# A change to a kernel

A Trainium2 kernel in raw Bass. Each change is traced through the code before it is run; then its result is given, and at the end why.

## The inputs

From the reference program:

~~~python
D_MODEL = 1024
BATCH = 1
SEQ = 1024
DEPTH = 1
DEC_BATCH = 8
DEC_SEQ = 1
PAST_LEN = 1024
PAGE_SIZE = 128
HEAD_DIM = 64
A_HEADS = 8
A_KV_HEADS = 4
A_GROUP = A_HEADS // A_KV_HEADS
D_ATTN = A_HEADS * HEAD_DIM
IDX_HEADS = 8
IDX_DIM = 64
TOPK_MAX = 256
Q_BLOCK = 128
N_BUCKETS = 32
MAX_DISTANCE = 128
H_HEADS = 8
H_KEY = 64
H_VAL = 64
D_HKEY = H_HEADS * H_KEY
D_HGRN = H_HEADS * H_VAL
HG_CHUNK = 64
D_MIX = D_ATTN + D_HGRN
EPS = 1e-6
SPLIT_WIDTHS = (D_ATTN, A_KV_HEADS * HEAD_DIM, A_KV_HEADS * HEAD_DIM, D_ATTN,
                IDX_HEADS * IDX_DIM, IDX_HEADS, IDX_DIM,
                D_HKEY, D_HKEY, D_HGRN, D_HGRN)
D_IN = sum(SPLIT_WIDTHS)
kernel_name = 'hymba_dsa_hgrn2_step'
F32 = jnp.float32
_drawn_inputs = setup_inputs
def setup_inputs(seed: int = 0) -> dict:
    key = jax.random.key(seed)
    ks = jax.random.split(key, 16)
    n_pages = PAST_LEN // PAGE_SIZE
    n_pool = (DEC_BATCH * n_pages * 5) // 4
    nrm = jax.random.normal
    page_table = jax.random.permutation(ks[0], n_pool)[:DEC_BATCH * n_pages]
    page_table = page_table.reshape(DEC_BATCH, n_pages).astype(jnp.int32)
    return {
        'x_prompt': nrm(ks[1], (BATCH, SEQ, D_MODEL), F32),
        'x_sample': nrm(ks[2], (DEC_BATCH, DEC_SEQ, D_MODEL), F32),
        'cache_k': nrm(ks[3], (DEPTH, n_pool, PAGE_SIZE, A_KV_HEADS, HEAD_DIM), F32),
        'cache_v': nrm(ks[4], (DEPTH, n_pool, PAGE_SIZE, A_KV_HEADS, HEAD_DIM), F32),
        'cache_ik': nrm(ks[5], (DEPTH, n_pool, PAGE_SIZE, IDX_DIM), F32),
        'state_hgrn': 0.5 * nrm(ks[6], (DEPTH, DEC_BATCH, H_HEADS, H_KEY, H_VAL), F32),
        'page_table': page_table,
        'rel_bias': 0.5 * nrm(ks[7], (N_BUCKETS, A_HEADS), F32),
        'ln_g': 1.0 + 0.1 * nrm(ks[8], (DEPTH, D_MODEL), F32),
        'w_in': nrm(ks[9], (DEPTH, D_MODEL, D_IN), F32) * D_MODEL ** -0.5,
        'q_norm_g': 1.0 + 0.1 * nrm(ks[10], (DEPTH, HEAD_DIM), F32),
        'k_norm_g': 1.0 + 0.1 * nrm(ks[11], (DEPTH, HEAD_DIM), F32),
        'hgrn_lb': nrm(ks[12], (DEPTH + 1, D_HKEY), F32),
        'hgrn_norm_g': 1.0 + 0.1 * nrm(ks[13], (DEPTH, H_VAL), F32),
        'w_out': nrm(ks[14], (DEPTH, D_MIX, D_MODEL), F32) * D_MIX ** -0.5,
    }
def setup_inputs(seed=0):
    import zlib
    import numpy as np
    out = dict(_drawn_inputs(seed))
    spreads = {}
    factors = {'rel_bias': 3.125, 'q_norm_g': 8.0}
    for name, (base, spread) in spreads.items():
        noise = np.random.default_rng([zlib.crc32(name.encode()), seed]).standard_normal(out[name].shape)
        drawn = base * np.exp(spread * noise) if base else spread * noise
        out[name] = __import__('jax').numpy.asarray(drawn.astype(out[name].dtype))
    for name, factor in factors.items():
        out[name] = (out[name] * factor).astype(out[name].dtype)
    return out
~~~

## The kernel

This version passes the check below. Parts that the changes do not touch are left out, as marked.

~~~python
import numpy as np
import concourse.bass as bass
from concourse import mybir
from contextlib import ExitStack
F32 = mybir.dt.float32
F32R = mybir.dt.float32r
BF16 = mybir.dt.bfloat16
F16 = mybir.dt.float16
I32 = mybir.dt.int32
ACT = mybir.ActivationFunctionType
ALU = mybir.AluOpType
AX = mybir.AxisListType
P = 128
D = 1024
KC = D // P
T = 1024
NT = T // P
SB = 8
TT = T + SB
PAST = 1024
NPG = PAST // P
NPOOL = 80
HD = 64
AH, KVH, IH, HH = 8, 4, 8, 8
NG = HH // 2
SUB = 32
NSUB = P // SUB
TOPK = 256
EPS = 1e-6
NEG = -1e30
UNSEEN = -3e38
UW = 256
NEAR = 2 * P
NCONST_ = 17 * 16
UL = 383
ROUNDS = 31
BR = SB * AH
def rows(i):
    return P if i < NT else SB
CHUNKS = [(0, 384), (384, 384), (768, 264)]
UNITS = [("iq", 0), ("iq", 1), ("ix", 0), ("hg", 0), ("hv", 0), ("hv", 1),
         ("hg", 1), ("gh", 0), ("k", 0), ("hg", 2), ("gh", 1), ("q", 0),
         ("hg", 3), ("ga", 0), ("q", 1), ("ga", 1), ("v", 0)]
NU = len(UNITS)
NUO = D // UW
UIX = UNITS.index(("ix", 0))
XW = IH + HD
def width(u):
    return XW if u == UIX else UW
def jobs(u):
# ... lines 51 to 56 stand in the diff
JOB0 = [0]
for _u in range(NU + NUO):
    JOB0.append(JOB0[-1] + len(jobs(_u)))
PJ = 4
STAGED = ("v", "gh", "ga", "q", "k")
HGU = [UNITS.index(("hg", j)) for j in range(NG)]
STG_UNITS = [u for u in range(NU) if UNITS[u][0] in STAGED]
# ... lines 64 to 71 left out
def hymba_step(nc, x_prompt, x_sample, w_main, w_ix, cache_kt, cache_v, cache_ikt, state, pages,
# ... lines 73 to 75 left out
    with ExitStack() as ctx:
        cur = [16512]
# ... lines 78 to 81 left out
        def sb(name, shape, dt=F32):
            off = cur[0]
            cur[0] += (size(shape, dt) + 31) // 32 * 32
            assert cur[0] <= 229344, (name, cur[0])
            return at(name, shape, dt, off)
        def over(start, *parts):
            out = []
            for name, shape, dt in parts:
                out.append(at(name, shape, dt, start))
                start += (size(shape, dt) + 31) // 32 * 32
            out.append(start)
            return out
        def sem(name):
            return ctx.enter_context(nc.semaphore(name))
        def ge(eng, s, v):
            if v > 0:
                eng.wait_ge(s, v)
        IDN = sb("ident", [P])
# ... lines 100 to 105 left out
        IW = sb("index_weight", [NT + 1, IH])
        STAT = sb("x_stats", [4, NT + 1])
# ... lines 108 to 114 left out
        IKNEW = sb("ik_new", [4])
        BITF = sb("bit_value", [ROUNDS])
        BITI = sb("bit", [ROUNDS], I32)
        CNT = sb("count", [7])
        NEED = sb("need", [7])
        U = sb("bits_so_far", [7], I32)
# ... lines 121 to 127 stand in the diff
        E8H = sb("head_select", [BR])
        HM = sb("head_mask", [2 * SB])
        E8B = sb("row_select_b", [BR], BF16)
        IWC = sb("index_weight_col", [1])
        WSEL = sb("index_weight_sel", [SB])
        HMT = sb("head_mask_tmp", [SB])
        MX = sb("row_max", [8])
# ... lines 135 to 146 stand in the diff
        QS, KA, KB, _ = over(XR0, ("qT_stack", [AH, T], F32R), ("kT_high_low", [KVH, T], F32R),
                             ("kT_low_high", [KVH, T], F32R))
        KS_, VS_, _ = over(XR0, ("keys_T", [2, 2, PAST], F32), ("values", [2, NPG, UW], F32))
        WR = sb("w_raw", [2, 4, UW])
# ... lines 151 to 157 stand in the diff
        S0 = cur[0]
        SC = sb("scores", [SCW])
        SCS = sb("scores_sample", [PAST + 32])
        R0_ = cur[0]
        RB = sb("relu", [2, T])
        XB, _e = over(S0, ("x_rows", [6, D], F32))
# ... lines 164 to 166 left out
        FB, QB, _ = over(R0_, ("decay_log", [T], F32), ("hq", [T], F32))
        PTS, _ = over(R0_, ("pT", [2, NT, P], F32))
# ... lines 169 to 172 left out
        IA = sb("ikT_high_low", [T], F32R)
        IB = sb("ikT_low_high", [T], F32R)
        HV, HK, QI, ATB, HO, _e = over(I0, ("hv", [NT + 1, 512], F32), ("hk", [T], F32), ("q_decayed", [T], F32),
                               ("intra", [2, 2, P], F32), ("ho_rows", [NT, P], F32))
# ... lines 177 to 182 stand in the diff
        KT = sb("k_ref", [NT * SUB * 10])
# ... lines 184 to 186 left out
        ST_OFF = cur[0]
# ... lines 188 to 199 stand in the diff
            ("prob_T", [NPG, BR], F32), ("prob_new", [BR], F32), ("v_new", [SB, UW], F32),
            ("out_by_head", [SB, UW], F32))
        assert _e <= XR0 + 66048
        S0T, VBT, QHP, _e = over(H0, ("state_in", [SB, NG, HD], F32), ("v_spread", [SB, NG, HD], F32),
                                 ("hq_padded", [SB * NG, BR], F32))
        HOSM, _e = over(_e, ("ho_sample", [HD], F32))
# ... lines 206 to 212 stand in the diff
            return PSA[r0:r, bank * 512 + o:bank * 512 + o + n]
        d_q = nc.dram_tensor("q_spill", [TT, 512], F32).ap()
        d_k = nc.dram_tensor("k_spill", [TT, UW], F32).ap()
# ... lines 216 to 219 left out
        d_ut = nc.dram_tensor("bias_spill", [AH, UL], F32)
# ... lines 221 to 230 left out
        def bc(ap, n):
            return bass.AP(ap.tensor, ap.offset, list(ap.ap) + [[0, n]])
        def rep(ap, n):
            return bass.AP(ap.tensor, ap.offset, [ap.ap[0], [0, n]] + list(ap.ap[1:]))
        def f(ap):
            return ap.bitcast(F32)
        def x_rows(i):
            return x_prompt[0, i * P:(i + 1) * P, :] if i < NT else x_sample[:, 0, :]
        OH, REL, _ = over(ST_OFF, ("bucket_of_distance", [UL], F32), ("rel_bias", [AH], F32))
# ... lines 240 to 245 stand in the diff
            link(eng.tensor_scalar(out.bitcast(I32), x.bitcast(I32), -0.5, 1597463007.0, ALU.mult, ALU.add))
            for _ in range(3):
                link(eng.tensor_tensor(tmp, out, out, ALU.mult))
                link(eng.tensor_tensor(tmp, tmp, x, ALU.mult))
                link(eng.tensor_scalar(tmp, tmp, -0.5, 1.5, ALU.mult, ALU.add))
                link(eng.tensor_tensor(out, out, tmp, ALU.mult))
        def load_weights(sp, u):
            w = width(u)
            for h in range(2):
# ... lines 255 to 257 left out
                sp.dma_start(WR[:, h, :, 0:w], src).then_inc(s[f"w_in{h}"], 16)
        def split_w(gp, u):
# ... lines 260 to 269 left out
            for h in range(2):
                gp.wait_ge(s["wh_done"], 2 * u + h + 1)
# ... lines 272 to 301 stand in the diff
            for hh in range(2):
                for b in range(SB):
                    sp.dma_start(VBT[hh * HD:(hh + 1) * HD, b, :, :],
# ... lines 305 to 311 stand in the diff
            for hh in range(2):
                for b in range(SB):
                    sp.dma_start(s_sample[0, b].rearrange("(j a) k v -> a k j v", a=2)[hh],
                                 S0T[hh * HD:(hh + 1) * HD, b, :, :]).then_inc(s["hso_out"], 16)
            sp.wait_ge(s["s_pe"], NA)
            sp.dma_start(VN1[0:1, :, :], v_sample[:, :, 0].rearrange("a b h d -> a b (h d)")).then_inc(s["sm_in"], 16)
            def load_pages(b, dst, src, name, done):
                if b >= 2:
                    sp.wait_ge(s[done], b - 1)
                for g in range(NPG):
                    page = sp.value_load(PT_[0:1, b * NPG + g:b * NPG + g + 1], min_val=0, max_val=NPOOL - 1)
                    if name == "kc_in":
                        sp.dma_start(dst[:, b % 2, :, g * P:(g + 1) * P],
                                     src[bass.ds(page, 1)].rearrange("a d j k -> (a d) j k")).then_inc(s[f"{name}{b % 2}"], 16)
# ... lines 326 to 338 left out
            def load_mix(i):
                ge(sp, s["mix_done"], i - 1)
                for dst, src in ((HOR, d_ho), (HGR, d_gh), (AGR, d_ga)):
                    sp.dma_start(dst[0:rows(i), i % 2, :], src[row0(i):row0(i) + rows(i), :])\
                        .then_inc(s[f"mix_in{i % 2}"], 16)
            sp.wait_ge(s["ks_pe"], SB)
            sp.wait_ge(s["ho_out"], 16 * NG)
# ... lines 346 to 348 left out
            for kv in range(KVH):
                sp.dma_start(d_ao.rearrange("b (k g d) -> k g b d", g=2, d=HD)[kv],
# ... lines 351 to 357 stand in the diff
            def y_part(n, a, b):
                u, i = n // (NT + 1), n % (NT + 1)
                c = slice(u * UW, (u + 1) * UW)
# ... lines 361 to 383 left out
            sp.wait_ge(s["y_out0"], NY * 8)
# ... lines 385 to 419 stand in the diff
            link(gp.tensor_tensor(S0T[:, :, :, :], S0T[:, :, :, :], spread(FS), ALU.mult))
            link(gp.tensor_tensor(VBT[:, :, :, :], VBT[:, :, :, :], spread(KSS), ALU.mult))
            gp.tensor_tensor(S0T[:, :, :, :], S0T[:, :, :, :], VBT[:, :, :, :], ALU.add).then_inc(s["hs_gp"], 1)
# ... lines 423 to 430 left out
            gp.wait_ge(s["sm_pe"], 1)
# ... lines 432 to 443 stand in the diff
                gain(i)
# ... lines 445 to 451 stand in the diff
                i = n // 2
                c = slice(i * P, (i + 1) * P)
                lo, hi = ps(5, 512, HD).rearrange("p (j t) -> p j t", t=P), ps(5, 512, P, HD).rearrange("p (j t) -> p j t", t=P)
                if n == 0:
                    act.wait_ge(s["br_l"], 1)
                act.wait_ge(s["b_pe"], n + 1)
                if n % 2 == 0:
                    act.activation(KA[0:HD, :, c], lo, ACT.Copy)
                    act.activation(KB[HD:P, :, c], hi, ACT.Copy).then_inc(s["b_h"], 1)
                else:
                    act.activation(QS[0:HD, 0:AH:2, c], lo, ACT.Copy)
                    act.activation(QS[HD:P, 1:AH:2, c], hi, ACT.Copy).then_inc(s["b_h"], 1)
            for m in range(NA + 1):
                for n in BUILD.get(m, []):
                    build(n)
                if m < NA:
# ... lines 468 to 471 left out
                    act.activation(PB[:, m % 3, 0:w], ps(2 * (m % 2), w), ACT.Exp, scale=HD ** -0.5, bias=NB[:, h:h + 1],
                                   accum_out=RS[:, t % 2, h:h + 1]).then_inc(s["s_exp"], 1)
# ... lines 474 to 492 left out
            act.activation(PSM[0:BR, 0:PAST + 1], ps(0, PAST + 1, BR), ACT.Exp, scale=HD ** -0.5, bias=NB[0:BR, 0:1],
                           accum_out=RS[0:BR, 0, 0:1]).then_inc(s["ks_exp"], 1)
            act.wait_ge(s["pt_pe"], 1)
# ... lines 496 to 512 stand in the diff
                for h in range(2):
                    n = 2 * i + h
                    act.wait_ge(s["mt_pe"], n + 1)
# ... lines 516 to 530 stand in the diff
                c = slice(i * P, (i + 1) * P)
                lo, hi = ps(5, 512, HD).rearrange("p (j t) -> p j t", t=P), ps(5, 512, P, HD).rearrange("p (j t) -> p j t", t=P)
                dve.wait_ge(s["b_h"], n + 1)
                if n % 2 == 0:
                    dve.tensor_tensor(KB[0:HD, :, c], lo, f(KA[0:HD, :, c]), ALU.subtract)
                    dve.tensor_tensor(KA[HD:P, :, c], hi, f(KB[HD:P, :, c]), ALU.subtract).then_inc(s["b_l"], 1)
# ... lines 537 to 565 left out
            link(dve.reduce_max(MX[0:BR, 0:1], ps(0, PAST + 1, BR), axis=AX.X))
            dve.tensor_scalar(NB[0:BR, 0:1], MX[0:BR, 0:1], -HD ** -0.5, None, ALU.mult).then_inc(s["ks_max"], 1)
            dve.wait_ge(s["ks_exp"], 1)
# ... lines 569 to 585 stand in the diff
                dve.tensor_tensor(MIX[0:r, sl, 0:512], AO[0:r, i, :], AGR[0:r, sl, :], ALU.mult)\
                    .then_inc(s["mix_done"], 1)
            def mix_low(i):
                for h in range(2):
                    n = 2 * i + h
                    dve.wait_ge(s["mt_h"], n + 1)
                    src = ps(6 + n % 2).rearrange("p (k t) -> p k t", t=P)[:, :, 0:rows(i)]
# ... lines 593 to 595 left out
            def add_residual(n):
                r = rows(n % (NT + 1))
                dve.wait_ge(s["job_pe"], JOB0[NU] + n + 1)
                dve.wait_ge(s[f"xr_in{n % 2}"], 16 * (n // 2 + 1))
# ... lines 600 to 611 stand in the diff
            for n in range(NT, NUO * (NT + 1)):
                add_residual(n)
        def pe_tail(pe, unit):
            def build(n):
                i, sl = n // 2, (n // 2) % 2
                pe.wait_ge(s["qk_done"], i + 1)
                ge(pe, s["b_l"], n)
                for j in range(4):
                    src = KR[:, sl, j, :, :].rearrange("p a d -> p (a d)") if n % 2 == 0 else QR[:, sl, j * P:(j + 1) * P]
                    last = pe.transpose(ps(5, P, o=j * P), src, IDN[:, :])
                last.then_inc(s["b_pe"], 1)
# ... lines 623 to 730 left out
        def _(sp):
# ... lines 732 to 759 left out
            for u in range(NU):
                kind, a = UNITS[u]
                if u + 2 < NU:
                    load_weights(sp, u + 2)
                if u == 0:
# ... lines 765 to 778 stand in the diff
                        ge(sp, s["job_act"], n + 1)
                        dst = {"gh": d_gh, "ga": d_ga, "q": d_q, "k": d_k}.get(kind)
# ... lines 781 to 785 left out
                        sp.dma_start(dst, STG[0:rows(i), staged % 4, :]).then_inc(s[f"stg_out{staged % 4}"], 16)
# ... lines 787 to 804 left out
            def link(ins):
                chain[0] += 1
                ins.then_inc(s["gp_chain"], 1)
                gp.wait_ge(s["gp_chain"], chain[0])
# ... lines 809 to 897 left out
        def _(act):
            chain = [0]
            def link(ins):
                chain[0] += 1
                ins.then_inc(s["act_chain"], 1)
                act.wait_ge(s["act_chain"], chain[0])
# ... lines 904 to 949 left out
            def chunk(kind, j, c):
                n = NT * j + c
                if kind == "intra":
# ... lines 953 to 958 left out
                    act.activation(KTN[:, n % 2, :], ps(6 + n % 2, P, o=256), ACT.Copy).then_inc(s["at_act"], 1)
# ... lines 960 to 964 left out
                else:
# ... lines 966 to 971 stand in the diff
                kind, a = UNITS[u]
                form, i, c = jobs(u)[q]
                n = JOB0[u] + q
                act.wait_ge(s["job_pe"], n + 1)
                bank = n % PJ
                r = rows(i) if form == "N" else P
                if kind == "iq":
                    t0, cw = CHUNKS[c]
                    lo, hi = max(2 * P - t0, 0), min(T - t0, cw)
# ... lines 981 to 984 left out
                    if c == 2:
                        act.wait_ge(s["init_gp"], 1)
                        iqp = IQP[:, :, :].rearrange("p a b -> p (a b)")
                        for hh in range(2):
                            for b2 in range(2):
                                last = act.activation(
# ... lines 991 to 998 stand in the diff
                    dst, samp, fn = ((FB, FS, ACT.Sigmoid), (QB, QSS, ACT.Silu))[i]
                    if q == 0 and a > 0:
                        act.wait_ge(s["prep_done"], a)
# ... lines 1002 to 1006 left out
                elif kind in STAGED:
                    g = staged[0]
# ... lines 1009 to 1014 stand in the diff
            act.activation(UT[0:AH, :], ps(6, UL, AH), ACT.Copy, scale=8.0).then_inc(s["tab_act"], 1)
# ... lines 1016 to 1022 left out
            for u in range(NU):
                if u + 1 < NU:
                    high_w(u + 1)
                for q in range(len(jobs(u))):
# ... lines 1027 to 1029 left out
                    for event in EVENTS.get(JOB0[u] + q, ()):
                        chunk(*event)
# ... lines 1032 to 1045 stand in the diff
                        ge(act, s["sc_acc"], m - 1)
                        act.activation(RB[:, m % 2, 0:w], ps(2 * (m % 2), w), ACT.Relu).then_inc(s["sc_relu"], 1)
                    act.wait_ge(s["out_done"], 32)
                    act.wait_ge(s["samp_pe"], 4)
                    act.activation(RSM[0:BR, :], ps(4, PAST + 1, BR), ACT.Relu).then_inc(s["samp_relu"], 1)
            act_tail(act, link, high_w)
        @block.vector
        def _(dve):
            chain = [0]
            def link(ins):
                chain[0] += 1
                ins.then_inc(s["dve_chain"], 1)
                dve.wait_ge(s["dve_chain"], chain[0])
# ... lines 1059 to 1064 stand in the diff
            dve.wait_ge(s["const_in"], NCONST_)
            dve.tensor_copy(BITI[:, :], BITF[:, :])
            dve.tensor_tensor(OML[:, :], LBR[:, 0, :], LBR[:, 1, :], ALU.subtract).then_inc(s["init_dve"], 1)
            dve.wait_ge(s["lb_act"], 1)
            dve.tensor_scalar(OML[:, :], LB[:, :], -1.0, 1.0, ALU.mult, ALU.add).then_inc(s["lb_done"], 1)
# ... lines 1070 to 1093 left out
            for u in range(UIX):
                for q, (form, i, c) in enumerate(jobs(u)):
                    n = JOB0[u] + q
                    t0, cw = CHUNKS[c]
                    lo, hi = max(2 * P - t0, 0), min(T - t0, cw)
                    j = 2 * UNITS[u][1] + i
                    dst = slice(t0 + lo - 2 * P, t0 + hi - 2 * P)
                    dve.wait_ge(s["job_act"], n + 1)
                    dve.tensor_tensor(IQS[HD:P, 2 * j, dst], ps(n % PJ, hi - lo, HD, o=lo), f(IQS[0:HD, 2 * j, dst]),
# ... lines 1103 to 1114 stand in the diff
            dve.tensor_scalar(WSEL[0:BR, :], HM[0:BR, 8:16], IWC[0:BR, 0:1], None, ALU.mult).then_inc(s["iw_sel"], 1)
            for m in range(IH * 6):
# ... lines 1117 to 1120 left out
                if h == 0:
                    ins = dve.tensor_scalar(sc, RB[:, m % 2, 0:w], IW[:, t, h:h + 1], None, ALU.mult)
# ... lines 1123 to 1125 left out
                ins.then_inc(s["sc_acc"], 1)
# ... lines 1127 to 1140 left out
            def rounds(a, b):
                start = chain[0]
                with dve.Fori(a, b) as it:
                    done = (it - a) * 10 + start
                    dve.scalar_tensor_tensor(CAND[:, :], U[:, :], BITI[:, bass.ds(it, 1)], XM[:, :],
                                             ALU.bitwise_or, ALU.bitwise_xor).then_inc(s["dve_chain"], 1)
                    dve.wait_ge(s["dve_chain"], done + 1)
                    count(lambda k, r: CAND[0:r, k:k + 1].bitcast(F32), ALU.is_ge, done + 1)
                    dve.tensor_scalar(HIT[:, :], CNT[:, :], float(TOPK), BITF[:, bass.ds(it, 1)],
                                      ALU.is_ge, ALU.mult).then_inc(s["dve_chain"], 1)
                    dve.wait_ge(s["dve_chain"], done + 9)
                    dve.tensor_tensor(U[:, :], U[:, :], HIT[:, :], ALU.bitwise_or).then_inc(s["dve_chain"], 1)
                    dve.wait_ge(s["dve_chain"], done + 10)
                chain[0] = start + 10 * (b - a)
# ... lines 1155 to 1158 left out
            def masks():
# ... lines 1160 to 1163 left out
                for k, r, sc, w in tiles:
# ... lines 1165 to 1168 left out
                                                  ALU.is_le, ALU.mult))
                    link(dve.scalar_tensor_tensor(JK[0:r, 0:w], sc, thr, CU[0:r, 0:w], ALU.is_gt, ALU.add))
# ... lines 1171 to 1183 stand in the diff
        @block.tensor
        def _(pe):
            pe.wait_ge(s["const_in"], NCONST_)
            pe.matmul(ps(6, UL, AH), REL[0:32, :], OH[0:32, :], start=True, stop=True).then_inc(s["tab_pe"], 1)
# ... lines 1188 to 1229 left out
            def unit(u, transpose_mix=None):
# ... lines 1231 to 1233 left out
                for q, (form, i, c) in enumerate(jobs(u)):
# ... lines 1235 to 1238 left out
                    if m >= JOB0[NU]:
                        pe.wait_ge(s["y_add"], m - JOB0[NU] + 1)
                    elif m >= 0:
                        pe.wait_ge(s["job_act"], m + 1)
# ... lines 1243 to 1248 left out
                    for k in range(KC):
                        for x, ww in ((XH, WH), (XL, WH), (XH, WL)):
# ... lines 1251 to 1257 stand in the diff
                                                 ww[:, sl, k, 0:w], start=first, stop=final)
                    last.then_inc(s["job_pe"], 1)
# ... lines 1260 to 1263 left out
            pe.wait_ge(s["init_act"], 1)
# ... lines 1265 to 1278 stand in the diff
                pe.wait_ge(s[f"ikc_in{sl}"], 256 * (bp // 2 + 1))
                for c in range(2):
# ... lines 1281 to 1287 stand in the diff
                t, h = m // IH + 2, m % IH
                ge(pe, s["sc_relu"], m - 1)
# ... lines 1290 to 1295 left out
            pe.wait_ge(s["sc_relu"], IH * 6)
# ... lines 1297 to 1309 left out
def _columns():
    q, k, v, ga, iq, ix, hq, hf, hi, gh = 0, 512, 768, 1024, 1536, 2048, 2120, 2632, 3144, 3656
    part = {"iq": iq, "hv": hi, "q": q, "k": k, "v": v, "gh": gh, "ga": ga}
# ... lines 1313 to 1319 stand in the diff
            out.append([(part[kind] + a * UW, UW)])
# ... lines 1321 to 1349 left out
def kernel(**inputs):
# ... lines 1351 to 1360 left out
    data = {
        "x_prompt": x["x_prompt"], "x_sample": x["x_sample"],
        "w_main": np.stack(main), "w_ix": unit_layout(parts[UIX]),
        "cache_kt": x["cache_k"][0].reshape(-1, P, 2, P).transpose(0, 3, 2, 1),
        "cache_v": x["cache_v"][0].reshape(-1, P, UW),
        "cache_ikt": x["cache_ik"][0].transpose(0, 2, 1),
# ... lines 1367 to 1377 left out
    for name, a in data.items():
        a = np.ascontiguousarray(a)
        arrays[f"in_{name}"] = a
        args.append(nc.dram_tensor(f"in_{name}", a.shape, mybir.dt.from_np(a.dtype), kind="ExternalInput").ap())
    for i, shape in enumerate(_OUTS):
        args.append(nc.dram_tensor(f"out_{i}", shape, F32, kind="ExternalOutput").ap())
# ... lines 1384 to 1386 left out
~~~

## The check

Each version is built for the chip and then run in the instruction-level simulator with its race detector on. The run must end, and the outputs must be finite and agree with the reference within bounds. A version can fail by a data race, a semaphore race, a deadlock, NaN or inf, wrong values, a read of memory that it has not written, or a refusal by the build. The simulator fills memory that was never written with NaN and refuses most reads of bytes that still belong to an earlier tile. The race detector takes semaphore waits and drains, with what follows from them, as order. Queue order serves between TensorE's matmuls and transposes, except in the row-tile case below; on another engine it does not order a compute instruction's write after an earlier compute instruction's read, whatever the distance. It also counts as data races, when nothing orders them, two engines on one PSUM bank and 32-partition quadrant, reads included; two matmuls from different row tiles of one tiling mode into one bank and quadrant; and two Pool instructions in which different Q7 cores both read or both write the same 16 partitions, the cores being counted from each operand's start partition. A wait on an engine's compute instruction covers its earlier compute instructions. Most reads of SBUF or PSUM bytes last written under another tensor's name are refused, padding included.

## Change 1, to the kernel above

~~~diff
--- before.py
+++ after.py
@@ -51,6 +51,8 @@
     kind = UNITS[u][0] if u < NU else "out"
     if kind == "iq":
         return [("T", b, c) for c in range(3) for b in range(2)]
+    if kind == "ix":
+        return [("T", 0, c) for c in range(3)]
     if kind == "hg":
         return [("T", b, c) for b in range(2) for c in range(3)]
     return [("N", i, 0) for i in range(NT + 1)]
@@ -121,7 +123,8 @@
         XM = sb("sign_flip", [7], I32)
         CAND = sb("candidate", [7], I32)
         HIT = sb("bit_kept", [7], I32)
-        NRM = sb("norm_stats", [3, 12])
+        SQK = sb("qk_square_sums", [3, NT + 1, 12])
+        SHO = sb("ho_square_sums", [3, NT, 8])
         DE = sb("chunk_decay", [2, NT])
         PT_ = sb("page_table", [SB * NPG], I32)
         E8 = sb("row_select", [BR])
@@ -135,12 +138,10 @@
         NB = sb("neg_max", [8])
         RS = sb("row_sum", [2, 8])
         RI = sb("row_sum_inv", [8])
-        MN = sb("mix_stats", [3, 2, 8])
+        MN = sb("ho_sample_stats", [3])
         UT = sb("bias_by_distance", [UL])
         EPSC = sb("eps", [1])
         ONE = sb("one", [1])
-        TRF = sb("causal_add_f", [P])
-        ANT = sb("antidiagonal", [P])
         XR0 = cur[0]
         XH = sb("xT_high", [KC, TT], F32R)
         XL = sb("xT_low", [KC, TT], F32R)
@@ -151,7 +152,7 @@
         W0 = cur[0]
         WH = sb("w_high", [2, KC, UW], F32R)
         WL = sb("w_low", [2, KC, UW], F32R)
-        BH, BL, VT, QR, KR, _e = over(W0, ("bias_high", [AH, NEAR], F32R), ("bias_low", [AH, NEAR], F32R),
+        BL, BH, VT, QR, KR, _e = over(W0, ("bias_low", [AH, NEAR], F32R), ("bias_high", [AH, NEAR], F32R),
                                       ("values_T", [NT, UW], F32), ("q_rows", [2, 512], F32),
                                       ("k_rows", [2, KVH, 2, HD], F32))
         assert _e <= cur[0]
@@ -177,6 +178,7 @@
         assert _e <= cur[0], (_e, cur[0])
         AO, PB, SQ, _e = over(I0, ("attn_out", [NT + 1, 512], F32), ("prob", [3, T], F32), ("square", [512], F32))
         assert _e <= cur[0]
+        TRF, ANT, _ = over(cur[0], ("causal_add_f", [P], F32), ("antidiagonal", [P], F32))
         STG = sb("stage", [4, UW])
         H0 = cur[0]
         QT = sb("q_ref", [2, T])
@@ -188,12 +190,13 @@
         ST = sb("hgrn_state", [NG, P])
         TMP = sb("state_add", [2, P])
         RM = sb("scan_keep", [T], BF16)
-        JA, IKN, _e = over(H0, ("square_junk", [D], F32), ("ik_rows", [NT + 1, 2, HD], F32))
+        IXT, IKN, _e = over(H0, ("ix_T", [TT], F32), ("ik_rows", [NT + 1, HD], F32))
+        JA, _ = over(H0, ("square_junk", [D], F32))
         IK0 = _e
         IKT, IQP, _e = over(IK0, ("index_keys_T", [2, PAST], F32), ("iq_padded", [4, BR], F32))
         assert _e <= H0 + 8192 + 10240
         RSM, _e = over(H0, ("relu_sample", [PAST + 1], F32))
-        BRAW, _e = over(XR0, ("bias_raw", [AH, NEAR], F32))
+        BRAW, _e = over(R0_, ("bias_raw", [AH, NEAR], F32))
         A0 = XR0 + 33024
         QPD, KNW, PSM, PTP, PTN, VN1, OSM, _e = over(
             A0, ("q_padded", [2, SB, BR], F32), ("k_new_T", [2, SB], F32), ("prob_sample", [PAST + 8], F32),
@@ -206,7 +209,7 @@
         assert _e <= cur[0], (_e, cur[0])
         HOR, HGR, AGR, MIX, _e = over(S0, ("ho_in", [2, 512], F32), ("hgate_in", [2, 512], F32),
                                       ("agate_in", [2, 512], F32), ("mix", [2, D], F32))
-        SQM, XRS, YST, _e = over(_e, ("mix_sq", [512], F32), ("x_res", [2, UW], F32), ("y_rows", [2, UW], F32))
+        XRS, YST, _e = over(_e, ("x_res", [2, UW], F32), ("y_rows", [2, UW], F32))
         assert _e <= R0_ + 8192, (_e, R0_)
         PSA = ctx.enter_context(nc.psum_tensor("psum", [P, 8 * 512], F32))
         def ps(bank, n=512, r=P, r0=0, o=0):
@@ -240,6 +243,8 @@
         def row0(i):
             return min(i, NT) * P
         ALLS = [sum(1 for g in range((NT + 1) * len(STG_UNITS)) if g % 4 == x) * 16 for x in range(4)]
+        QOUT = [sum(1 for g in range((NT + 1) * (STG_UNITS.index(UNITS.index(("q", 1))) + 1)) if g % 4 == x) * 16
+                for x in range(4)]
         NA = NT * AH
         BUILD = {0: [0, 1], **{2 * (n - 1): [n] for n in range(2, 2 * NT)}}
         def inverse_root(eng, link, out, x, tmp):
@@ -272,30 +277,29 @@
                 gp.tensor_tensor(WL[:, u % 2, 4 * h:4 * h + 4, 0:w], WR[:, h, :, 0:w],
                                  f(WH[:, u % 2, 4 * h:4 * h + 4, 0:w]), ALU.subtract)\
                     .then_inc(s["wl_done"], 1)
+        def load_rows(sp, i):
+            sl, r = i % 2, rows(i)
+            if i < 2:
+                for x in range(4):
+                    sp.wait_ge(s[f"stg_out{x}"], QOUT[x])
+                sp.wait_ge(s["job_pe"], JOB0[NU - 1])
+            ge(sp, s["b_pe"], 2 * (i - 1))
+            ge(sp, s[f"k_out{sl}"], 16 * (i // 2))
+            for x in range(2):
+                sp.dma_start(KR[0:r, sl, :, x, :], d_k[row0(i):row0(i) + r, :].rearrange("t (h d) -> t h d", d=HD))\
+                    .then_inc(s[f"qr_in{sl}"], 16)
+            sp.dma_start(QR[0:r, sl, :], d_q[row0(i):row0(i) + r, :]).then_inc(s[f"qr_in{sl}"], 16)
         def sp_tail(sp):
-            sp.wait_ge(s["job_pe"], JOB0[NU])
-            sp.wait_ge(s["tab_out"], 16)
-            sp.dma_start(BRAW[:, :, :], bass.AP(d_ut, 0, [[1, P], [UL, AH], [1, NEAR]]))\
-                .then_inc(s["braw_in"], 16)
-            for x in range(4):
-                sp.wait_ge(s[f"stg_out{x}"], ALLS[x])
-            sp.dma_start(VT[:, :, :], v_prompt[0, 0].rearrange("(t p) h d -> p t (h d)", p=P)).then_inc(s["kv_in"], 16)
-            def load_rows(i):
-                sl, r = i % 2, rows(i)
-                ge(sp, s["b_pe"], 2 * (i - 1))
-                ge(sp, s[f"k_out{sl}"], 16 * (i // 2))
-                for x in range(2):
-                    sp.dma_start(KR[0:r, sl, :, x, :], d_k[row0(i):row0(i) + r, :].rearrange("t (h d) -> t h d", d=HD))\
-                        .then_inc(s[f"qr_in{sl}"], 16)
-                sp.dma_start(QR[0:r, sl, :], d_q[row0(i):row0(i) + r, :]).then_inc(s[f"qr_in{sl}"], 16)
             def store_keys(i):
                 sp.wait_ge(s["qk_done"], i + 1)
                 sp.dma_start(k_prompt[0, 0, i * P:(i + 1) * P] if i < NT else k_sample[0, :, 0],
                              KR[0:rows(i), i % 2, :, 0, :]).then_inc(s[f"k_out{i % 2}"], 16)
-            load_rows(0)
-            load_rows(1)
+            for x in range(4):
+                sp.wait_ge(s[f"stg_out{x}"], ALLS[x])
+            sp.wait_ge(s["job_pe"], JOB0[NU])
+            sp.dma_start(VT[:, :, :], v_prompt[0, 0].rearrange("(t p) h d -> p t (h d)", p=P)).then_inc(s["kv_in"], 16)
             store_keys(0)
-            load_rows(2)
+            load_rows(sp, 2)
             sp.wait_ge(s["out_done"], 64)
             sp.dma_start(S0T[:, :, :, :], state.rearrange("a k b j v -> (a k) b j v")).then_inc(s["h0_in"], 16)
             sp.wait_ge(s["hv_out"], 32)
@@ -305,7 +309,7 @@
                                  bass.AP(d_hv, b * 512 + hh * HD, [[0, HD], [P, NG], [1, HD]])).then_inc(s["h0_in"], 16)
             for i in range(3, NT + 1):
                 store_keys(i - 2)
-                load_rows(i)
+                load_rows(sp, i)
             store_keys(NT - 1)
             store_keys(NT)
             sp.wait_ge(s["hs_gp"], 1)
@@ -351,7 +355,7 @@
                              OSM[2 * kv:2 * kv + 2, :, kv * HD:(kv + 1) * HD]).then_inc(s["aos_out"], 16)
             sp.wait_ge(s["aos_out"], 64)
             sp.dma_start(AO[0:SB, NT, :], d_ao).then_inc(s["aos_in"], 16)
-            sp.wait_ge(s["hs_act"], 1)
+            sp.wait_ge(s["hs_norm"], 1)
             sp.dma_start(d_ho[T:TT, :].rearrange("b (h v) -> (b h) v", v=HD), HOSM[0:BR, :]).then_inc(s["ho_out"], 16)
             sp.wait_ge(s["ho_out"], 16 * (NG + 1))
             NY = NUO * (NT + 1)
@@ -385,35 +389,30 @@
             sp.wait_ge(s["y_out1"], NY * 8)
             sp.wait_ge(s["hso_out"], 16 * 2 * SB)
         def gp_tail(gp, link):
-            def head_sums(r, heads, out):
-                sq = SQ[0:r, 0:heads * HD].rearrange("p (h d) -> p h d", d=HD)
-                w = HD // 2
-                while w > 1:
-                    link(gp.tensor_tensor(sq[:, :, 0:w], sq[:, :, 0:w], sq[:, :, w:2 * w], ALU.add))
-                    w //= 2
-                link(gp.tensor_tensor(out, sq[:, :, 0], sq[:, :, 1], ALU.add))
+            def roots(t):
+                x, out, tmp = (t[:, k, :, :].rearrange("p i h -> p (i h)") for k in (0, 1, 2))
+                link(gp.tensor_scalar(x, x, 1.0 / HD, EPS, ALU.mult, ALU.add))
+                inverse_root(gp, link, out, x, tmp)
             def norm(i):
                 r, sl = rows(i), i % 2
                 gp.wait_ge(s[f"qr_in{sl}"], 48 * (i // 2 + 1))
                 q = QR[0:r, sl, :].rearrange("p (h d) -> p h d", d=HD)
                 k = KR[0:r, sl, :, :, :].rearrange("p h x d -> p h (x d)")
-                link(gp.tensor_tensor(SQ[0:r, :], QR[0:r, sl, :], QR[0:r, sl, :], ALU.mult))
-                head_sums(r, AH, NRM[0:r, 0, 0:AH])
-                link(gp.tensor_tensor(SQ[0:r, 0:UW].rearrange("p (h d) -> p h d", d=HD), k[:, :, 0:HD], k[:, :, 0:HD], ALU.mult))
-                head_sums(r, KVH, NRM[0:r, 0, AH:12])
-                link(gp.tensor_scalar(NRM[0:r, 0, :], NRM[0:r, 0, :], 1.0 / HD, EPS, ALU.mult, ALU.add))
-                inverse_root(gp, link, NRM[0:r, 1, :], NRM[0:r, 0, :], NRM[0:r, 2, :])
-                link(gp.tensor_tensor(q, q, bc(NRM[0:r, 1, 0:AH], HD), ALU.mult))
+                link(gp.tensor_tensor(q, q, bc(SQK[0:r, 1, i, 0:AH], HD), ALU.mult))
                 link(gp.tensor_tensor(q, q, rep(QG[0:r, :], AH), ALU.mult))
-                link(gp.tensor_tensor(k, k, bc(NRM[0:r, 1, AH:12], 2 * HD), ALU.mult))
+                link(gp.tensor_tensor(k, k, bc(SQK[0:r, 1, i, AH:12], 2 * HD), ALU.mult))
                 k = KR[0:r, sl, :, :, :].rearrange("p h x d -> p (h x) d")
                 ins = gp.tensor_tensor(k, k, rep(KG[0:r, :], 2 * KVH), ALU.mult)
                 if i == NT:
                     link(ins)
                     ins = gp.tensor_copy(SQ[0:r, 0:UW].rearrange("p (h d) -> p h d", d=HD), KR[0:r, sl, :, 0, :])
                 ins.then_inc(s["qk_done"], 1)
+            gp.wait_ge(s["job_act"], JOB0[UNITS.index(("q", 1)) + 1])
+            roots(SQK)
             for i in range(NT + 1):
                 norm(i)
+            gp.wait_ge(s["o_act"], NT * NG)
+            roots(SHO)
             gp.wait_ge(s["h0_in"], 16 * (1 + 2 * SB))
             def spread(x):
                 return bass.AP(x, 0, [[NG * SB, P], [1, SB], [SB, NG], [0, HD]])
@@ -432,12 +431,13 @@
             gp.memset(QPD[:, :, :, :], 0.0).then_inc(s["hs_gp"], 1)
             def gain(i):
                 r, sl = rows(i), i % 2
-                gp.wait_ge(s["mix_sum"], i + 1)
-                link(gp.tensor_scalar(MN[0:r, 0, sl, :], MN[0:r, 0, sl, :], 1.0 / HD, EPS, ALU.mult, ALU.add))
-                inverse_root(gp, link, MN[0:r, 1, sl, :], MN[0:r, 0, sl, :], MN[0:r, 2, sl, :])
                 gp.wait_ge(s[f"mix_in{i % 2}"], 48 * (i // 2 + 1))
                 hg = HGR[0:r, i % 2, :].rearrange("p (h d) -> p h d", d=HD)
                 gp.tensor_tensor(hg, hg, rep(HNG[0:r, :], HH), ALU.mult).then_inc(s["mix_g"], 1)
+            gp.wait_ge(s["hs_act"], 1)
+            link(gp.tensor_scalar(MN[0:BR, 0:1], MN[0:BR, 0:1], 1.0 / HD, EPS, ALU.mult, ALU.add))
+            inverse_root(gp, link, MN[0:BR, 1:2], MN[0:BR, 0:1], MN[0:BR, 2:3])
+            gp.tensor_scalar(HOSM[0:BR, :], HOSM[0:BR, :], MN[0:BR, 1:2], 0.0, ALU.mult, ALU.add).then_inc(s["hs_norm"], 1)
             split_w(gp, NU)
             split_w(gp, NU + 1)
             for i in range(NT + 1):
@@ -445,7 +445,7 @@
             split_w(gp, NU + 2)
             split_w(gp, NU + 3)
         def act_tail(act, link, high_w):
-            act.wait_ge(s["job_pe"], JOB0[NU])
+            act.wait_ge(s["job_pe"], JOB0[NU - 1])
             act.wait_ge(s["braw_in"], 16)
             act.activation(BH[:, :, :], BRAW[:, :, :], ACT.Copy).then_inc(s["br_h"], 1)
             def build(n):
@@ -496,17 +496,13 @@
             act.activation(PTP[:, :, :], ps(4, 512).rearrange("p (g n) -> p g n", n=BR), ACT.Copy)
             act.activation(PTN[0:1, :], ps(5, BR, 1), ACT.Copy).then_inc(s["pt_act"], 1)
             act.wait_ge(s["hs_pe"], 1)
+            act.activation(ps(6, HD, BR, o=320), ps(6, HD, BR, o=256), ACT.Square, accum_out=MN[0:BR, 0:1])
             act.activation(HOSM[0:BR, :], ps(6, HD, BR, o=256), ACT.Copy).then_inc(s["hs_act"], 1)
             act.wait_ge(s["vs_pe"], SB)
             act.activation(OSM[0:SB, :, :].rearrange("p b n -> p (b n)"), ps(0, 4 * 512, SB), ACT.Copy)\
                 .then_inc(s["vs_act"], 1)
             high_w(NU)
             high_w(NU + 1)
-            def mix_square(i):
-                r = rows(i)
-                act.wait_ge(s[f"mix_in{i % 2}"], 48 * (i // 2 + 1))
-                ge(act, s["mix_sum"], i)
-                act.activation(SQM[0:r, :], HOR[0:r, i % 2, :], ACT.Square).then_inc(s["mix_ss"], 1)
             def mix_high(i):
                 if i == 0:
                     act.wait_ge(s["aos_out"], 64)
@@ -516,15 +512,13 @@
                     src = ps(6 + n % 2).rearrange("p (k t) -> p k t", t=P)[:, :, 0:rows(i)]
                     act.activation(XH[:, 4 * h:4 * h + 4, row0(i):row0(i) + rows(i)], src, ACT.Copy)\
                         .then_inc(s["mt_h"], 1)
-            mix_square(0)
             for i in range(NT + 1):
-                if i < NT:
-                    mix_square(i + 1)
                 mix_high(i)
             high_w(NU + 2)
             high_w(NU + 3)
         def dve_tail(dve, link):
             dve.wait_ge(s["br_h"], 1)
+            dve.wait_ge(s["job_pe"], JOB0[NU])
             dve.tensor_tensor(BL[:, :, :], BRAW[:, :, :], f(BH[:, :, :]), ALU.subtract).then_inc(s["br_l"], 1)
             def build(n):
                 i = n // 2
@@ -569,17 +563,13 @@
             link(dve.reciprocal(RI[0:BR, 0:1], RS[0:BR, 0, 0:1]))
             dve.tensor_scalar(PSM[0:BR, 0:PAST + 1], PSM[0:BR, 0:PAST + 1], RI[0:BR, 0:1], None, ALU.mult)\
                 .then_inc(s["ks_norm"], 1)
-            def mix_sum(i):
-                r = rows(i)
-                dve.wait_ge(s["mix_ss"], i + 1)
-                dve.reduce_sum(MN[0:r, 0, i % 2, :], SQM[0:r, :].rearrange("p (h d) -> p h d", d=HD), axis=AX.X)\
-                    .then_inc(s["mix_sum"], 1)
             def mix_rows(i):
                 r, sl = rows(i), i % 2
                 ge(dve, s["mt_pe"], 2 * (i - 1))
                 dve.wait_ge(s["mix_g"], i + 1)
-                ho = HOR[0:r, sl, :].rearrange("p (h d) -> p h d", d=HD)
-                link(dve.tensor_tensor(ho, ho, bc(MN[0:r, 1, sl, :], HD), ALU.mult))
+                if i < NT:
+                    ho = HOR[0:r, sl, :].rearrange("p (h d) -> p h d", d=HD)
+                    link(dve.tensor_tensor(ho, ho, bc(SHO[0:r, 1, i, :], HD), ALU.mult))
                 link(dve.tensor_tensor(MIX[0:r, sl, 512:1024], HOR[0:r, sl, :], HGR[0:r, sl, :], ALU.mult))
                 if i == NT:
                     dve.wait_ge(s["aos_in"], 16)
@@ -600,12 +590,10 @@
                 ge(dve, s[f"y_out{n % 2}"], 16 * (n // 2))
                 dve.tensor_tensor(YST[0:r, n % 2, :], ps((JOB0[NU] + n) % PJ, UW, r), XRS[0:r, n % 2, :], ALU.add)\
                     .then_inc(s["y_add"], 1)
-            mix_sum(0)
             mix_rows(0)
             for i in range(NT + 1):
                 if i < NT:
-                    mix_sum(i + 1)
-                    mix_rows(i + 1)
+                        mix_rows(i + 1)
                 mix_low(i)
                 if i >= 1:
                     add_residual(i - 1)
@@ -765,14 +753,20 @@
                     for b in range(4):
                         load_index_keys(b)
                 if u == UIX:
-                    ge(sp, s["job_act"], JOB0[u + 1])
-                    sp.dma_start(ik_prompt[0, 0].rearrange("(t p) d -> p t d", p=P), IKN[:, 0:NT, 0, :])\
+                    sp.wait_ge(s["ik_rows"], 3)
+                    sp.dma_start(ik_prompt[0, 0].rearrange("(t p) d -> p t d", p=P), IKN[:, 0:NT, :])\
                         .then_inc(s["out_done"], 16)
-                    sp.dma_start(ik_sample[0, :, 0, :], IKN[0:SB, NT, 0, :]).then_inc(s["out_done"], 16)
+                    sp.dma_start(ik_sample[0, :, 0, :], IKN[0:SB, NT, :]).then_inc(s["out_done"], 16)
                     for b in range(4, SB):
                         load_index_keys(b)
                     ge(sp, s["tab_act"], 1)
                     sp.dma_start(d_ut.ap(), UT[0:AH, :]).then_inc(s["tab_out"], 16)
+                if u == NU - 1:
+                    sp.wait_ge(s["tab_out"], 16)
+                    sp.wait_ge(s["prep_done"], NG)
+                    sp.dma_start(BRAW[:, :, :], bass.AP(d_ut, 0, [[1, P], [UL, AH], [1, NEAR]])).then_inc(s["braw_in"], 16)
+                    load_rows(sp, 0)
+                    load_rows(sp, 1)
                 for i in range(NT + 1):
                     n = JOB0[u] + i
                     if kind in STAGED:
@@ -966,6 +960,9 @@
                     act.wait_ge(s["o_pe"], n + 1)
                     if c == 0:
                         ge(act, s["ho_out"], 16 * j)
+                    for hh in range(2):
+                        act.activation(ps(4, HD, o=P + hh * HD), ps(4, HD, o=hh * HD), ACT.Square,
+                                       accum_out=SHO[:, 0, c, 2 * j + hh:2 * j + hh + 1])
                     act.activation(HO[:, c, :], ps(4, P), ACT.Copy).then_inc(s["o_act"], 1)
             staged = [0]
             def evac(u, q):
@@ -991,8 +988,11 @@
                                     iqp[b2 * HD:(b2 + 1) * HD, 8 * b2 + 2 * j + hh:4 * BR:BR + 16],
                                     ps(bank, SB, (hh + 1) * HD, hh * HD, 256)[:, b2:SB:2], ACT.Copy)
                 elif kind == "ix":
-                    act.activation(IW[0:r, i, :], ps(bank, IH, r), ACT.Copy, scale=float(IH ** -0.5 * HD ** -0.5))
-                    last = act.activation(IKN[0:r, i, :, :], rep(ps(bank, HD, r, o=IH), 2), ACT.Copy)
+                    t0, cw = CHUNKS[c]
+                    hi = min(T - t0, cw)
+                    act.activation(IXT[0:XW, t0:t0 + cw], ps(bank, cw, XW), ACT.Copy)
+                    act.activation(IA[0:HD, t0:t0 + hi], ps(bank, hi, HD), ACT.Copy)
+                    last = act.activation(IB[HD:P, t0:t0 + hi], ps(bank, hi, HD), ACT.Copy)
                 elif kind == "hg":
                     t0, cw = CHUNKS[c]
                     hi = min(T - t0, cw)
@@ -1009,6 +1009,11 @@
                     ge(act, s[f"stg_out{g % 4}"], 16 * (g // 4))
                     last = act.activation(STG[0:r, g % 4, :], ps(bank, UW, r),
                                           ACT.Silu if kind in ("gh", "ga") else ACT.Copy)
+                    if kind in ("q", "k"):
+                        h0 = AH if kind == "k" else a * 4
+                        for h in range(4):
+                            last = act.activation(ps(bank, HD, r, o=UW + h * HD), ps(bank, HD, r, o=h * HD), ACT.Square,
+                                                  accum_out=SQK[0:r, 0, i, h0 + h:h0 + h + 1])
                     staged[0] += 1
                 last.then_inc(s["job_act"], 1)
             act.wait_ge(s["tab_pe"], 1)
@@ -1032,14 +1037,16 @@
                 if u - 1 in HGU:
                     prep_exp(HGU.index(u - 1))
                 if u == UIX:
-                    for g in range(2):
-                        act.wait_ge(s["ik_t"], g + 1)
-                        c = slice(512 * g, 512 * g + 512)
-                        act.activation(IA[0:HD, c], ps(6 + g, 512, HD), ACT.Copy)
-                        act.activation(IB[HD:P, c], ps(6 + g, 512, P, HD), ACT.Copy).then_inc(s["ik_h"], 1)
-                    act.wait_ge(s["ik_t"], 3)
-                    act.activation(IKNEW[0:HD, :], ps(6, SB, HD)[:, 0:SB:2], ACT.Copy)
-                    act.activation(IKNEW[HD:P, :], ps(6, SB, P, HD)[:, 1:SB:2], ACT.Copy).then_inc(s["ik_h"], 1)
+                    act.wait_ge(s["job_act"], JOB0[UIX + 1])
+                    act.activation(IKNEW[0:HD, :], IXT[0:HD, T:TT:2], ACT.Copy)
+                    act.activation(IKNEW[HD:P, :], IXT[0:HD, T + 1:TT:2], ACT.Copy).then_inc(s["ik_h"], 1)
+                    for g, (lo, hi) in enumerate(((0, 5), (5, NT), (NT, NT + 1))):
+                        act.wait_ge(s["ik_t"], min(g, 1) + 1)
+                        r = rows(lo)
+                        src = ps(6 + min(g, 1), 512, r)[:, (lo - 5 * min(g, 1)) * XW:(hi - 5 * min(g, 1)) * XW]\
+                            .rearrange("p (i n) -> p i n", n=XW)
+                        act.activation(IW[0:r, lo:hi, :], src[:, :, HD:XW], ACT.Copy, scale=float(IH ** -0.5 * HD ** -0.5))
+                        act.activation(IKN[0:r, lo:hi, :], src[:, :, 0:HD], ACT.Copy).then_inc(s["ik_rows"], 1)
                     for m in range(IH * 6):
                         w = P * (m // IH + 3)
                         act.wait_ge(s["sc_pe"], m + 1)
@@ -1059,6 +1066,7 @@
             dve.memset(STAT[:, 0, :], 1.0)
             dve.memset(EPSC[:, :], EPS)
             dve.memset(ONE[:, :], 1.0)
+            dve.memset(SQK[:, 0, :, :], 1.0)
             dve.memset(CNT[:, :], 0.0)
             dve.memset(U[:, :], 0).then_inc(s["init_dve"], 1)
             dve.wait_ge(s["init_dve"], 1)
@@ -1103,12 +1111,13 @@
                                       ALU.subtract)
                     dve.tensor_tensor(IQS[0:HD, 2 * j + 1, dst], ps(n % PJ, hi - lo, P, HD, lo),
                                       f(IQS[HD:P, 2 * j + 1, dst]), ALU.subtract).then_inc(s["iq_low"], 1)
-            for g in range(2):
-                c = slice(512 * g, 512 * g + 512)
-                dve.wait_ge(s["ik_h"], g + 1)
-                dve.tensor_tensor(IB[0:HD, c], ps(6 + g, 512, HD), f(IA[0:HD, c]), ALU.subtract)
-                dve.tensor_tensor(IA[HD:P, c], ps(6 + g, 512, P, HD), f(IB[HD:P, c]), ALU.subtract)\
-                    .then_inc(s["ik_l"], 1)
+            for c, (t0, cw) in enumerate(CHUNKS):
+                n = JOB0[UIX] + c
+                hi = min(T - t0, cw)
+                dve.wait_ge(s["job_act"], n + 1)
+                for stack in (IB[0:HD, t0:t0 + hi], IA[HD:P, t0:t0 + hi]):
+                    ins = dve.tensor_tensor(stack, ps(n % PJ, hi, HD), f(IA[0:HD, t0:t0 + hi]), ALU.subtract)
+                ins.then_inc(s["ik_l"], 1)
             dve.wait_ge(s["iw_pe"], 1)
             link(dve.tensor_tensor(HMT[0:BR, :], ps(7, IH, BR), HM[0:BR, 0:8], ALU.mult))
             link(dve.reduce_sum(IWC[0:BR, :], HMT[0:BR, :], axis=AX.X))
@@ -1171,13 +1180,13 @@
                     m = MSK[:, 2 * SC0[k + 2]:2 * SC0[k + 2] + w] if k < 6 else MSKS[0:SB, 0:w]
                     dve.tensor_scalar(m, JK[0:r, 0:w], -1.0, -NEG, ALU.add, ALU.mult).then_inc(s["masks"], 1)
                     dve.wait_ge(s["masks"], k + 1)
-            rounds(0, 3)
+            rounds(0, 4)
             scan(0)
-            rounds(3, 13)
+            rounds(4, 13)
             scan(1)
-            rounds(13, 26)
+            rounds(13, 22)
             scan(2)
-            rounds(26, ROUNDS)
+            rounds(22, ROUNDS)
             masks()
             scan(3)
             dve_tail(dve, link)
@@ -1251,7 +1260,8 @@
                             first, final = k == 0 and x is XH and ww is WH, k == KC - 1 and ww is WL
                             if form == "T":
                                 t0, cw = CHUNKS[c]
-                                last = pe.matmul(ps(n % PJ, cw), ww[:, sl, k, i * P:(i + 1) * P], x[:, k, t0:t0 + cw],
+                                m_ = XW if u == UIX else P
+                                last = pe.matmul(ps(n % PJ, cw, m_), ww[:, sl, k, i * P:i * P + m_], x[:, k, t0:t0 + cw],
                                                  start=first, stop=final)
                             else:
                                 last = pe.matmul(ps(n % PJ, w, rows(i)), x[:, k, row0(i):row0(i) + rows(i)],
@@ -1265,14 +1275,13 @@
             for u in range(UIX + 1):
                 unit(u)
             pe.wait_ge(s["job_act"], JOB0[UIX + 1])
-            for g, (lo, hi) in enumerate(((0, 4), (4, 8), (8, 9))):
-                if g == 2:
-                    pe.wait_ge(s["ik_l"], 1)
+            for g, (lo, hi) in enumerate(((0, 5), (5, NT + 1))):
                 for i in range(lo, hi):
-                    last = pe.transpose(ps(6 + g % 2, rows(i), o=(i - lo) * P), IKN[0:rows(i), i, :, :].rearrange("p a d -> p (a d)"),
-                                        IDN[0:rows(i), 0:rows(i)])
+                    last = pe.transpose(ps(6 + g, XW, rows(i), o=(i - lo) * XW), IXT[0:XW, row0(i):row0(i) + rows(i)],
+                                        IDN[0:XW, 0:XW])
                 last.then_inc(s["ik_t"], 1)
-            pe.wait_ge(s["ik_l"], 2)
+            pe.wait_ge(s["ik_l"], 3)
+            pe.wait_ge(s["ik_rows"], 3)
             pe.matmul(ps(7, IH, BR), E8[0:8, :], IW[0:8, NT, :], start=True, stop=True).then_inc(s["iw_pe"], 1)
             def sample_products(bp):
                 sl = bp % 2
@@ -1281,7 +1290,7 @@
                     pe.matmul(ps(4 + c, 512, BR), IQP[:, bp, :], IKT[:, sl, c * 512:(c + 1) * 512], start=bp == 0, stop=bp == 3)
                 pe.matmul(ps(6, 1, BR), IQP[:, bp, :], IKNEW[:, bp:bp + 1], start=bp == 0, stop=bp == 3)\
                     .then_inc(s["samp_pe"], 1)
-            pe.wait_ge(s["ik_h"], 3)
+            pe.wait_ge(s["ik_h"], 1)
             for bp in (0, 1):
                 sample_products(bp)
             for m in range(IH * 6):
@@ -1313,7 +1322,7 @@
     out = []
     for kind, a in UNITS:
         if kind == "ix":
-            out.append([(ix, XW)])
+            out.append([(ix + IH, HD), (ix, IH)])
         elif kind == "hg":
             out.append([(hf + a * P, P), (hq + a * P, P)])
         else:
~~~

### Trace

1. Hunks in order.
 - `jobs`: unit ix becomes 3 "T" jobs instead of 9 "N" jobs.
 - `SQK`, `SHO` replace `NRM`; `MN` shrinks; `TRF`, `ANT` go under `STG`.
 - `BL`/`BH` swap places over `W0`; `BRAW` moves to `R0_`; `IXT`, `IKN`, `JA` are laid out anew over `H0`; `SQM` goes.
 - `QOUT` is added; `load_rows` 0 and 1 and the `BRAW` load move into SP's unit NU-1.
 - GP: `roots` replaces per-row sums; the sample `HOSM` is normalised under `hs_norm`.
 - ACT: Square with `accum_out` into `SQK`, `SHO`, `MN`, with PSUM scratch; ix evacuation into `IXT`, `IA`, `IB`; new `ik_rows`.
 - DVE: `ik_l` from job banks, a memset of `SQK`, new round splits, `mix_sum` removed.
 - PE: M = 72 for ix, transposes from `IXT`, changed waits. Host: ix columns reordered.

2. Is the ix numbering consistent? iq gives 2 × 6 = 12 jobs, ix jobs are 12, 13, 14, on banks 0, 1, 2 of `PJ = 4`. The next unit starts at n = 15, bank 3, whose last earlier job is iq job 11, which DVE also reads. PE passes `pe.wait_ge(s["ik_l"], 3)` first, and DVE's iq subtractions precede its ik ones, so that read is covered. The ix banks' DVE reads are covered by the same wait before the score matmuls use banks 0 to 3.

3. ix values. Host columns are now `(ix + IH, HD), (ix, IH)`: 64 key columns, then 8 weights. The matmul takes 72 rows and `IXT[0:72]` receives them. `IA[0:HD]` and `IB[HD:P]` hold the rounded keys; DVE writes bank minus `f(IA[0:HD])` to `IB[0:HD]` and `IA[HD:P]`. Both inputs start at partition 0. For c = 2, `hi = min(256, 264) = 256`, so 768 to 1024 is written. All four halves are complete.

4. Transposes: g = 0 takes i = 0..4, 5 × 72 = 360 columns of bank 6; g = 1 takes i = 5..8, 288 columns of bank 7. ACT's third trip has lo = 8, offset (8-5) × 72 = 216, r = 8, and waits `ik_t` 2. It reads only the 8 written rows. ACT on bank 6 beside PE on bank 7 is two banks. The bank 7 matmul and the bank 6 sample products come after `ik_rows` 3, so PE writes neither bank under ACT's reads. `ik_h` 1 covers both halves of `IKNEW`.

5. `H0` bytes: `IXT` 0..4128, `IKN` 4128..6432, `IKT` 6432..14624, `IQP` to 15648, under 18432. `JA` shares `IXT`; its squares feed the statistics, hence xT, hence `job_pe`, before the first ix evacuation. `RSM` ends at 4128 and so covers `IXT` but not `IKN`; ACT writes it after `samp_pe` 4, behind PE's transposes.

6. Does SP stall at UIX? `ik_rows` 3 needs ACT, GP, DVE and PE through the ix unit, and the next unit's weights; weights of u + 2 are issued before. The second group of index keys is wanted only by later sample products. No cycle in the printed lines.

7. Overlay at `W0`. `WH` has two slots of 8192 bytes: `BL` is slot 0, `BH` slot 1. `VT` is `WL` slot 0, `QR` and `KR` are slot 1. Unit 16 uses slot 0, unit 15 slot 1. `BH`, `QR`, `KR` wait for `JOB0[NU - 1]`, which ends unit 15; `BL` and `VT` wait for `JOB0[NU]`. The swap is what makes the early start lawful. ACT's writes into `XR0` (`KA`) still follow `br_l`, hence the end of all units.

8. `BRAW`, 8192 bytes, is exactly `FB` plus `QB`. SP waits `prep_done` NG, the same count ACT uses before refilling `FB` (`prep_done`, a). The lines that raise `prep_done` are left out. DVE's read of `BRAW` raises `br_l`; ACT's first build waits for it, before later use of `PTS`.

9. Can `stg_out{x} >= QOUT[x]` be met by a different increment? Units gh0, k, gh1, q0, ga0, q1 give 54 jobs, but ga1 is also in flight. ACT waits `16 * (g // 4)` before refilling a slot, so each semaphore has one DMA out at a time. The count names the right stores. The Trainium skill warns against two DMAs sharing a semaphore in flight; that does not occur here.

10. New SP waits at u = 16: SP has already seen `job_act` for the last unit 15 job, so `job_pe` `JOB0[16]` is true. The four `stg_out` waits concern issued DMAs. `prep_done` 4 belongs to the hg unit 12, and DVE's rounds and scans do not wait on these SP loads in the lines shown. No deadlock visible.

11. `SQK`: k fills heads 8..11, q 0..3 and 4..7, for all nine i. Rows 8..127 at i = 8 were never evacuated; `dve.memset(SQK[:, 0, :, :], 1.0)` supplies them. ACT's first `SQK` write follows its `sc_acc` waits, so the memset is ordered ahead. GP's `roots` waits `job_act` to the end of q1, and `last` is the final Square, so every sum is in.

12. Square scratch goes to columns 256..511 of the job's own bank, which a 256-wide job leaves unused; fp32, so the skill's 4-byte PSUM write rule holds. PE refills that bank after `job_act`. For the o chunk the scratch is bank 4 columns 128..255, and for the sample bank 6 columns 320..383; ACT was already reading those banks there. Whether other live data sits in these columns lies in left-out lines.

13. `SHO`: 32 events × 2 heads fill 8 × 8 entries on 128 rows; GP waits `o_act` 32. DVE uses it after `mix_g`, raised by GP later than `roots(SHO)`. Removing `mix_square` drops ACT's `mix_in` wait, but DVE's read of `HOR` is still behind GP's `mix_in` wait through `mix_g`.

14. Sample: Square sum then copy under `hs_act`; GP scales `HOSM` after linked `MN` steps, SP stores it after `hs_norm`, and `mix_rows` skips scaling at i = NT. Normalised exactly once. ACT reaches `hs_act` before `high_w(NU)`, so GP's wait ahead of `split_w(gp, NU)` closes no loop.

15. Could earlier `qk_done` let PE's `build(0)` write bank 5 under an old reader? It can now precede the end of ACT's unit 16 work. The printed chunk lines use banks 4, 6 and 7; other bank 5 users are left out. It stays a residual risk.

16. Remaining: `TRF` and `ANT` lie under stage slot 0, first written at unit 7, far after constants load; their readers are left out. Rounds 0–4, 4–13, 13–22, 22–31 still cover 31. Net SBUF growth is about 0.7 KiB. The code that creates `hs_norm` and `ik_rows` is not printed and no hunk changes it.

17. No printed line yields a fault. The riskiest access is the early `QR`/`KR` load over `w_low` slot 1, closed by `sp.wait_ge(s["job_pe"], JOB0[NU - 1])` with the per-slot `QOUT` waits. Unseen bank 4/5 and `R0_` users leave a data race as the likeliest alternative. The forecast is a pass.

Verdict before the run: it passes the check (chance of passing: 73 in 100).

### Result

The version passed the check.

## Why change 1 passed

A near version read memory that it had not written, or went out of bounds:

~~~text
RuntimeError: Attempt to read data for sbuf tensor qk_square_sums_74 (id: 31) accessed memory that's partially uninitialized
~~~

From that version to this one:

~~~diff
--- before.py
+++ after.py
@@ -1067,4 +1067,5 @@
             dve.memset(EPSC[:, :], EPS)
             dve.memset(ONE[:, :], 1.0)
+            dve.memset(SQK[:, 0, :, :], 1.0)
             dve.memset(CNT[:, :], 0.0)
             dve.memset(U[:, :], 0).then_inc(s["init_dve"], 1)
~~~

The easiest place to break is the merged `roots(SQK)`. Its first instruction reads all of plane 0, 128 partitions by 9 row blocks by 12 heads. ACT fills that plane through `accum_out=SQK[0:r, 0, i, ...]`. With `r = rows(i)`, block i = 8 receives only partitions 0 to 7, so partitions 8 to 127 of its 12 columns get no sum. The earlier `norm` had cut its statistics to `0:r`, so nothing unwritten was read there.

`dve.memset(SQK[:, 0, :, :], 1.0)` writes those bytes first. The near version lacks only that line, and its message names `qk_square_sums` as partially uninitialized. The message does not name the reader; `roots(SQK)` is the likely one, since the other printed reads of `SQK` use `0:r`. The deciding rule comes from the check and the message: unwritten memory may as a rule not be read by an arithmetic instruction like the first one of `roots(SQK)`, even where the results go unused.

Planes 1 and 2 need no fill, because `inverse_root` writes them over the same full range before reading. `SHO` needs none either: its 8 blocks all have 128 rows. The memset is ordered ahead of ACT's sums by the score loop's `sc_acc` waits on DVE, and ahead of GP by its `job_act` wait.

On a chip. No chip run of this version is shown, and a pass in the simulator leaves that open.

The trace in hindsight. The forecast was right, and step 11 decided it: it found partitions 8 to 127 at i = 8 without a sum, named the memset that fills them, and ordered it before ACT's writes. The recounts agree: 54 staged jobs in step 9, 64 `SHO` entries in step 13, and 736 bytes of net growth in step 16.

Steps 5, 8, 12, 15 and 16 rest partly on left-out lines (the `JA` users, the `prep_done` increments, other users of banks 4 to 6, the `TRF` and `ANT` readers). The pass settles those doubts for the simulator and its race detector only. Step 17 named the early `QR`/`KR` load as riskiest, while the near run broke at step 11's place.

To carry over. When per-block statistics cut to the valid rows are merged into one operation over a whole buffer, check which partitions of the short last block were ever written and which line fills the rest before the first read.
